# A change to a kernel

A Trainium2 kernel in raw Bass. Each change is traced through the code before it is run; then its result is given, and at the end why.

## The inputs

From the reference program:

~~~python
D_MODEL = 1024
BATCH = 1
SEQ = 1024
DEPTH = 1
DEC_BATCH = 1
DEC_SEQ = 512
PAST_LEN = 128
D_FF = 2816
N_HEADS_A = 8
N_KV_A = 2
HEAD_DIM_A = 64
GROUP_A = N_HEADS_A // N_KV_A
WINDOW = 128
BLOCK = 128
N_HEADS_B = 8
Q_LORA = 256
KV_LORA = 128
NOPE_B = 64
ROPE_B = 32
QK_DIM_B = NOPE_B + ROPE_B
V_DIM_B = 64
ROPE_THETA = 10000.0
EPS = 1e-6
A_Q = N_HEADS_A * HEAD_DIM_A
A_KV = N_KV_A * HEAD_DIM_A
IN_WIDTH = A_Q + 2 * A_KV + Q_LORA + KV_LORA + ROPE_B
MIX_WIDTH = N_HEADS_A * HEAD_DIM_A + N_HEADS_B * V_DIM_B
N_MOD = 9
kernel_name = "hymba_swa_mla_macaron_adaln_encoder"
_drawn_inputs = setup_inputs
def setup_inputs(seed: int = 0) -> dict:
    key = jax.random.key(seed)
    ks = jax.random.split(key, 32)
    f32 = jnp.float32
    def nrm(k, shape, std):
        return jax.random.normal(k, shape, f32) * std
    def gain(k, dim):
        return 1.0 + 0.02 * jax.random.normal(k, (DEPTH, dim), f32)
    L = DEPTH
    return {
        "x_prompt": nrm(ks[0], (BATCH, SEQ, D_MODEL), 1.0),
        "x_sample": nrm(ks[1], (DEC_BATCH, DEC_SEQ, D_MODEL), 1.0),
        "c_prompt": nrm(ks[2], (BATCH, D_MODEL), 1.0),
        "c_sample": nrm(ks[3], (DEC_BATCH, D_MODEL), 1.0),
        "ada_w": nrm(ks[4], (L, D_MODEL, N_MOD * D_MODEL), D_MODEL ** -0.5),
        "ada_b": nrm(ks[5], (L, N_MOD * D_MODEL), 0.02),
        "ffn1_norm": gain(ks[6], D_MODEL),
        "ffn1_wg": nrm(ks[7], (L, D_MODEL, D_FF), D_MODEL ** -0.5),
        "ffn1_wu": nrm(ks[8], (L, D_MODEL, D_FF), D_MODEL ** -0.5),
        "ffn1_wd": nrm(ks[9], (L, D_FF, D_MODEL), D_FF ** -0.5),
        "mix_norm": gain(ks[10], D_MODEL),
        "w_in": nrm(ks[11], (L, D_MODEL, IN_WIDTH), D_MODEL ** -0.5),
        "swa_q_norm": gain(ks[12], HEAD_DIM_A),
        "swa_k_norm": gain(ks[13], HEAD_DIM_A),
        "swa_sink": nrm(ks[14], (L, N_HEADS_A), 0.5),
        "mla_q_lora_norm": gain(ks[15], Q_LORA),
        "mla_w_uq": nrm(ks[16], (L, Q_LORA, N_HEADS_B * QK_DIM_B), Q_LORA ** -0.5),
        "mla_kv_lora_norm": gain(ks[17], KV_LORA),
        "mla_w_ukv": nrm(ks[18], (L, KV_LORA, N_HEADS_B * (NOPE_B + V_DIM_B)), KV_LORA ** -0.5),
        "mla_q_norm": gain(ks[19], QK_DIM_B),
        "mla_k_norm": gain(ks[20], QK_DIM_B),
        "w_out": nrm(ks[21], (L, MIX_WIDTH, D_MODEL), MIX_WIDTH ** -0.5),
        "ffn2_norm": gain(ks[22], D_MODEL),
        "ffn2_wg": nrm(ks[23], (L, D_MODEL, D_FF), D_MODEL ** -0.5),
        "ffn2_wu": nrm(ks[24], (L, D_MODEL, D_FF), D_MODEL ** -0.5),
        "ffn2_wd": nrm(ks[25], (L, D_FF, D_MODEL), D_FF ** -0.5),
        "final_norm": gain(ks[26], D_MODEL),
    }
def setup_inputs(seed=0):
    import zlib
    import numpy as np
    out = dict(_drawn_inputs(seed))
    spreads = {}
    factors = {'ffn1_norm': 6.682,
     'mix_norm': 8.0,
     'swa_q_norm': 8.0,
     'swa_k_norm': 8.0,
     'swa_sink': 8.0,
     'mla_q_lora_norm': 8.0,
     'mla_kv_lora_norm': 8.0,
     'mla_q_norm': 8.0,
     'mla_k_norm': 8.0,
     'ffn2_norm': 7.522,
     'final_norm': 2.823}
    for name, (base, spread) in spreads.items():
        noise = np.random.default_rng([zlib.crc32(name.encode()), seed]).standard_normal(out[name].shape)
        drawn = base * np.exp(spread * noise) if base else spread * noise
        out[name] = __import__('jax').numpy.asarray(drawn.astype(out[name].dtype))
    for name, factor in factors.items():
        out[name] = (out[name] * factor).astype(out[name].dtype)
    return out
~~~

## The kernel

This version passes the check below. Parts that the changes do not touch are left out, as marked.

~~~python
from contextlib import ExitStack
import concourse.bass as bass
import numpy as np
from concourse import mybir
F32 = mybir.dt.float32
F32R = mybir.dt.float32r
BF16 = mybir.dt.bfloat16
ALU = mybir.AluOpType
ACT = mybir.ActivationFunctionType
AX_X = mybir.AxisListType.X
P = 128
D = 1024
KD = D // P
S_PROMPT, S_SAMPLE = 1024, 512
TOK = S_PROMPT + S_SAMPLE
CH = 512
NCH = TOK // CH
NT = TOK // P
TPC = CH // P
F = 2816
FT = F // P
# ... lines 22 to 24 left out
HA, KVA, DA = 8, 2, 64
HB, NOPE, ROPE, VB = 8, 64, 32, 64
QKB = NOPE + ROPE
# ... lines 28 to 32 left out
ROW_KVL = ROW_QL + QL // P
ROW_QN = ROW_KVL + 1
# ... lines 35 to 41 stand in the diff
ADA_PER = (NJ - ADA_FIRST) // ADA_ITS
ADA_AT = (1, 3, 4, 7, 8, 9)
def build(nc, io):
    with ExitStack() as ctx:
        def sem(name):
            return ctx.enter_context(nc.semaphore(name))
        def sb(scope, name, shape, dt=F32):
            return scope.enter_context(nc.sbuf_tensor(name, shape, dt))
        PS = ctx.enter_context(nc.psum_tensor("PS", [P, 8, 512], F32))
        ident = sb(ctx, "ident", [P, P])
        ones = sb(ctx, "ones", [P, P])
        eps_col = sb(ctx, "eps_col", [P, 3])
        par = sb(ctx, "par", [P, NROW])
        mod = sb(ctx, "mod", [P, NJ, NCH])
# ... lines 56 to 61 stand in the diff
                if offset:
                    e.enter_context(nc.sbuf_tensor(f"pad_{items[0][0]}", [P, offset // 4], F32))
                return [e.enter_context(nc.sbuf_tensor(name, shape, dt)) for name, shape, dt in items]
        HW = 2 * KD * TOK * 4
# ... lines 66 to 89 left out
        sA = ExitStack()
# ... lines 91 to 98 stand in the diff
        sH.close()
        sS = ExitStack()
        sb(sS, "o_swa_hi", [P, KD // 2, TOK], F32R)
# ... lines 102 to 108 stand in the diff
        mbuf, esink, rden, mask, ident16, sink = placed(HW + 58560, [
            ("mbuf", [P, MR, QKB + 8], F32), ("esink", [P, MR, 4], F32), ("rden", [P, 2, 4], F32),
            ("mask", [P, 2, P], BF16), ("ident16", [P, P], BF16), ("sink", [P, HA], F32)])
        uq_hi, uq_lo, ukv_hi, ukv_lo, win_hi, win_lo = placed(0, [
            ("uq_hi", [P, 2, HB * QKB], F32R), ("uq_lo", [P, 2, HB * QKB], F32R),
            ("ukv_hi", [P, HB * (NOPE + VB)], F32R), ("ukv_lo", [P, HB * (NOPE + VB)], F32R),
            ("win_hi", [P, KD, W_IN], F32R), ("win_lo", [P, KD, W_IN], F32R)])
# ... lines 116 to 128 left out
        hn, qT_st, ht_hi, kT_st = placed(HW, [
            ("hn", [P, KD, P], F32), ("qT_st", [QKB, 2, HB, P], F32R), ("ht_hi", [P, KD, P], F32R),
            ("kT_st", [QKB, 2, HB, P], F32R)])
        rstd_m, gw_a, gw_b, rope_in, ropeb_in, tab_a, tab_bk, tab_bq, cT_hi, cT_lo = placed(HW + 24576, [
            ("rstd_m", [P, TOK], F32), ("gw_a", [P, 2, 2, DA], F32), ("gw_b", [P, 2, 2, ROPE], F32),
# ... lines 134 to 144 stand in the diff
        scr_sw = nc.dram_tensor("scr_sw", (NT, P, 2, 5 * P), F32, kind="Internal").ap()
# ... lines 146 to 152 stand in the diff
        mix_pieces += [(w_in[k * P:(k + 1) * P, :], win_in[:, k, :], win_hi[:, k, :], win_lo[:, k, :]) for k in range(KD)]
        N_MW = len(mix_pieces)
# ... lines 155 to 184 left out
        sq_used = sem("sq_used")
# ... lines 186 to 199 left out
        acc_done = sem("acc_done")
        ffn_done = sem("ffn_done")
        out_done = sem("out_done")
        class Steps:
            made = []
            def __init__(self, owner, name, *steps):
                self.sem, self.steps, self.owner, self.i = sem(name), steps, owner, 0
                Steps.made.append(self)
            def at(self, tile, step):
                return tile * len(self.steps) + (4 * len(self.steps) + self.steps.index(step) + 1)
            def tick(self, step):
                assert self.steps[self.i % len(self.steps)] == step, (step, self.i)
                self.i += 1
                return self.sem, 1
        def start_counts(eng, owner):
            for s in Steps.made:
                if s.owner == owner:
                    eng.sem_inc(s.sem, 4 * len(s.steps))
# ... lines 218 to 225 left out
        aM = Steps("act", "act_mla", "q_copied", "v_copied", "k_square", "q_root", "k_root")
        aT = Steps("act", "act_mla_T", "qT", "kT")
        aS = Steps("act", "act_swa_T", "swT")
# ... lines 229 to 235 stand in the diff
        gM = Steps("pool", "pool_mla", "table")
# ... lines 237 to 240 left out
        scores_done, exps_done, pv_done = sem("scores_done"), sem("exps_done"), sem("pv_done")
        acc_kept, out_back = sem("acc_kept"), sem("out_back")
        den_chain, rden_ready, o_scaled = sem("den_chain"), sem("rden_ready"), sem("o_scaled")
        o_turned, o_hi_done, o_lo_done = sem("o_turned"), sem("o_hi_done"), sem("o_lo_done")
        att_set, ones_rows = sem("att_set"), sem("ones_rows")
        mw_landed = [sem(f"mw_landed{i}") for i in range(N_MW)]
        mw_hi_ready, mw_ready = sem("mw_hi_ready"), sem("mw_ready")
        rope_landed, ropeb_landed, gains_landed = sem("rope_landed"), sem("ropeb_landed"), sem("gains_landed")
        ones_set = sem("ones_set")
        va_written, sw_written, vb_written = sem("va_written"), sem("sw_written"), sem("vb_written")
        mq_written, mk_written = sem("mq_written"), sem("mk_written")
        att_consts, swa_landed = sem("att_consts"), sem("swa_landed")
        k_landed, v_landed = [sem(f"k_landed{i}") for i in range(6)], [sem(f"v_landed{i}") for i in range(2)]
# ... lines 254 to 259 stand in the diff
        y_root, y_rstd, fgain_landed = sem("y_root"), sem("y_rstd"), sem("fgain_landed")
        y_written = [sem(f"y_written{i}") for i in range(YR)]
        block = ctx.enter_context(nc.Block())
        RS, WS, DS = 2, 3, 2
        NPAIR = FT // 2
# ... lines 265 to 514 left out
        NPP = KD // 2
# ... lines 516 to 788 left out
        def tok(u):
            return bass.ds(u * P, P)
# ... lines 791 to 813 left out
            pe.wait_ge(vM.sem, vM.at(u, "k_rope"))
# ... lines 815 to 880 left out
        def act_l(act, u):
            act.wait_ge(pL.sem, pL.at(u, "latent_T"))
            act.wait_ge(pM.sem, pM.at(u - 1, "kv"))
# ... lines 884 to 887 left out
        def act_m(act, u):
# ... lines 889 to 892 left out
            act.activation(q2, PS[:, 6:8, 0:384], ACT.Copy)
            act.activation(s2_, PS[:, 6:8, 0:384], ACT.Square).then_inc(*aM.tick("q_copied"))
# ... lines 895 to 901 stand in the diff
            act.activation(m_sq[:, :, 0:NOPE], kv[:, :, 0:NOPE], ACT.Square).then_inc(*aM.tick("k_square"))
            act.activation(st[:, 16:24], st[:, 16:24], ACT.Sqrt, bias=eps_col[:, 2:3]).then_inc(*aM.tick("q_root"))
        def act_k_root(act, u):
            act.wait_ge(vM.sem, vM.at(u, "k_sum"))
            act.activation(st[:, 24:32], st[:, 24:32], ACT.Sqrt, bias=eps_col[:, 0:1], scale=1.0 / QKB) \
               .then_inc(*aM.tick("k_root"))
        def act_t(act, u):
            act.wait_ge(pT_.sem, pT_.at(u, "qT"))
            act.wait_ge(mq_written, (u - 1) * 32 + 64)
            act.activation(qT_st[:, 0, :, :].rearrange("p (b h) t -> p b (h t)", b=2), PS[0:QKB, 4:6, :], ACT.Copy,
                           scale=par[0:QKB, ROW_QN:ROW_QN + 1]).then_inc(*aT.tick("qT"))
            act.wait_ge(pT_.sem, pT_.at(u, "kT"))
            act.wait_ge(mk_written, (u - 1) * 32 + 64)
            act.activation(kT_st[:, 0, :, :].rearrange("p (b h) t -> p b (h t)", b=2), PS[0:QKB, 6:8, :], ACT.Copy,
                           scale=par[0:QKB, ROW_KN:ROW_KN + 1]).then_inc(*aT.tick("kT"))
# ... lines 917 to 952 left out
            dve.wait_ge(vZ.sem, vZ.at(u, "rot2"))
# ... lines 954 to 956 left out
            dve.wait_ge(vZ.sem, vZ.at(u, "rot1"))
# ... lines 958 to 969 left out
        def dve_m(dve, u):
            dve.wait_ge(aM.sem, aM.at(u, "q_copied"))
            dve.tensor_reduce(st[:, 16:24], m_sq[:, :, :], AX_X, ALU.add).then_inc(*vM.tick("q_sum"))
            qr, m_t = qb_sb[:, :, NOPE:QKB], m_sq[:, :, NOPE:QKB]
            hd = ROPE // 2
            dve.wait_ge(vM.sem, vM.at(u, "q_sum"))
# ... lines 976 to 979 left out
            i.then_inc(*vM.tick("rot2"))
            dve.wait_ge(vM.sem, vM.at(u, "rot2"))
            dve.tensor_tensor(qr, qr, tab_bq[:, 0:1, :].to_broadcast([P, HB, ROPE]), ALU.mult).then_inc(*vM.tick("rot1"))
            dve.wait_ge(vM.sem, vM.at(u, "rot1"))
            dve.tensor_tensor(qr, qr, m_t, ALU.add).then_inc(*vM.tick("q_rope"))
        def dve_m_norm(dve, u):
            dve.wait_ge(aM.sem, aM.at(u, "q_root"))
            dve.reciprocal(st[:, 16:24], st[:, 16:24]).then_inc(*vM.tick("q_rstd"))
# ... lines 988 to 993 stand in the diff
            dve.tensor_scalar(st[:, 24:32], st[:, 24:32], krs[:, bass.ds(u, 1)], None, ALU.add) \
               .then_inc(*vM.tick("k_sum"))
        def dve_k(dve, u):
            dve.wait_ge(aM.sem, aM.at(u, "k_root"))
            dve.reciprocal(st[:, 24:32], st[:, 24:32]).then_inc(*vM.tick("k_rstd"))
            dve.wait_ge(vM.sem, vM.at(u, "k_rstd"))
            dve.wait_ge(gZ.sem, gZ.at(u, "kr2"))
            dve.wait_ge(pT_.sem, pT_.at(u - 1, "kT"))
            kv = PS[:, 4:6, :].rearrange("p b (h c) -> p (b h) c", c=NOPE + VB)
            rk = st[:, 24:32].unsqueeze(2)
            dve.tensor_tensor(kb_sb[:, :, 0:NOPE], kv[:, :, 0:NOPE], rk.to_broadcast([P, HB, NOPE]), ALU.mult)
            dve.tensor_tensor(kb_sb[:, :, NOPE:QKB], krr[:, bass.ds(u, 1), :].to_broadcast([P, HB, ROPE]),
                              rk.to_broadcast([P, HB, ROPE]), ALU.mult).then_inc(*vM.tick("k_rope"))
        def dve_t(dve, u):
            for i, (name, lo, st_, row, written) in enumerate((("qT", "q_lo", qT_st, ROW_QN, mq_written),
# ... lines 1009 to 1011 left out
                dve.scalar_tensor_tensor(out=st_[:, 1, :, :].rearrange("p (b h) t -> p b (h t)", b=2),
                                         in0=PS[0:QKB, 4 + 2 * i:6 + 2 * i, :], scalar=par[0:QKB, row:row + 1],
                                         in1=hi.bitcast(F32), op0=ALU.mult, op1=ALU.subtract).then_inc(*vT.tick(lo))
        def pool_x(pool, u):
            static = isinstance(u, int)
            pool.wait_ge(rstd_ready, NCH + u // TPC + 1 if static else 2 * NCH)
            if not (static and u == 0):
                pool.wait_ge(gN.sem, gN.at(u - 1, "h_lo"))
                pool.wait_ge(aN.sem, aN.at(u - 1, "h_hi"))
# ... lines 1021 to 1029 stand in the diff
            pool.wait_ge(aN.sem, aN.at(u, "h_hi"))
            pool.tensor_tensor(ht_lo[:, :, :], hn[:, :, :], ht_hi[:, :, :].bitcast(F32), ALU.subtract) \
                .then_inc(*gN.tick("h_lo"))
        def pool_z(pool, u):
            pool.wait_ge(rope_landed, u * 16 + 16)
            pool.wait_ge(vZ.sem, vZ.at(u - 1, "rot1"))
            pool.tensor_tensor(tab_a[:, :, :, :].rearrange("p s v d -> p s (v d)"), gw_a[:, :, :, :].rearrange("p s v d -> p s (v d)"),
                               rope_in[:, 0:2 * DA].unsqueeze(1).to_broadcast([P, 2, 2 * DA]), ALU.mult)
            pool.tensor_tensor(tab_bk[:, :, :].rearrange("p v d -> p (v d)"), gw_b[:, 1, :, :].rearrange("p v d -> p (v d)"),
                               rope_in[:, 2 * DA:], ALU.mult).then_inc(*gZ.tick("tables"))
# ... lines 1040 to 1052 left out
        def pool_m(pool, u):
            pool.wait_ge(ropeb_landed, u * 16 + 16)
            pool.wait_ge(vM.sem, vM.at(u - 1, "rot1"))
            pool.tensor_tensor(tab_bq[:, :, :].rearrange("p v d -> p (v d)"), gw_b[:, 0, :, :].rearrange("p v d -> p (v d)"),
                               ropeb_in[:, :], ALU.mult).then_inc(*gM.tick("table"))
        def sp_z(sp, u):
            sp.wait_ge(aZ.sem, aZ.at(u, "z_copied"))
            sp.dma_start(scr_va[bass.ds(u, 1)].rearrange("a p c -> p (a c)"), z_sb[:, 640:768]).then_inc(va_written, 16)
        def sp_rope(sp, u):
            sp.wait_ge(gZ.sem, gZ.at(u - 1, "tables"))
            sp.dma_start(rope_in[:, :], io["rope"][bass.ds(u, 1)].rearrange("a p d -> p (a d)")).then_inc(rope_landed, 16)
        def sp_ropeb(sp, u):
# ... lines 1065 to 1067 left out
        def sp_s(sp, u):
            sp.wait_ge(vS.sem, vS.at(u, "sw_lo"))
            sp.dma_start(scr_sw[bass.ds(u, 1)].rearrange("a p i c -> p (a i c)"),
# ... lines 1071 to 1084 stand in the diff
        def turns(eng, plan, done=()):
            lags = [lag for _, lag in plan]
            lo, hi = max(lags), NT + min(lags)
            for u in range(min(lags), lo):
                for stage, lag in plan:
                    if 0 <= u - lag < NT and (stage, u - lag) not in done:
                        stage(eng, u - lag)
            with eng.Fori(lo, hi) as u:
                for stage, lag in plan:
                    stage(eng, u - lag)
            for u in range(hi, NT + max(lags)):
                for stage, lag in plan:
                    if 0 <= u - lag < NT:
                        stage(eng, u - lag)
        def mix_pe(pe):
            pe.wait_ge(mw_ready, N_MW)
# ... lines 1101 to 1112 left out
        def mix_dma(sp):
            sp.wait_ge(w_ready, PER_FFN + RS)
            gain = {"a": (DA, ("swa_q_norm", "swa_k_norm"), gw_a, 0), "b": (ROPE, ("mla_q_norm", "mla_k_norm"), gw_b, NOPE)}
            for d, names, dst, c0 in gain.values():
                for s, name in enumerate(names):
                    g, hd = io[name][0, :], d // 2
# ... lines 1119 to 1125 stand in the diff
                self.u, self.kind, self.tile0, self.keys = u, kind, tile0, keys
                self.head, self.group, self.part, self.seq = head, group, part, seq
                self.nk = len(keys)
# ... lines 1129 to 1133 left out
                self.q, self.q_sem = (q_swa, q_swa_landed) if self.swa else (q_ring, q_landed)
        units = []
        seqs = ((0, S_PROMPT // P), (S_PROMPT // P, S_SAMPLE // P))
        for first, n in seqs:
            for tile in range(first, first + n):
                for g in range(KVA):
                    keys = [k for k in (tile - 1, tile, tile + 1) if first <= k < first + n]
                    units.append(Unit(len(units), "swa", tile, keys, group=g))
        N_SWA = len(units)
        for seq, (first, n) in enumerate(seqs):
# ... lines 1144 to 1146 left out
        NU = len(units)
        steps = [(un, t) for un in units for t in range(un.nk)]
        first_step, maxes_before = {}, {}
        for un in units:
            first_step[un.u] = sum(v.nk for v in units[:un.u])
            maxes_before[un.u] = sum(v.pieces for v in units[:un.u])
# ... lines 1153 to 1158 stand in the diff
            return head % 2 if seq == 0 else 2 + head % 4
        def k_cols(seq, head):
            n = (S_PROMPT, S_SAMPLE)[seq]
# ... lines 1162 to 1164 left out
        def q_count(u):
# ... lines 1166 to 1178 stand in the diff
                    c = (2 * piece + j) * P
# ... lines 1180 to 1204 left out
        def pe_scores(pe, un, t):
            i = first_step[un.u] + t
            if i >= 2:
                pe.wait_ge(exps_done, i - 1)
            out, key = PS[:, 2 + i % 2, :], un.keys[t]
            if t == 0:
                pe.wait_ge(m_row, un.u + 1)
            if un.swa:
                g = un.group
                pe.matmul(out, swa_ka[:, key, g, :], un.q[:, un.slot, 0, :], start=True, stop=False)
                mm = pe.matmul(out, swa_kb[0:DA + 1, key, g, :], un.q[0:DA + 1, un.slot, 1, :], start=False, stop=True)
                if key != un.tile0:
                    mm = pe.matmul(out.rearrange("p (h q) -> p h q", h=4), ident16[:, :],
                                   mask[:, int(key < un.tile0):int(key < un.tile0) + 1, :].to_broadcast([P, 4, P]),
                                   start=False, stop=True, skip_group_check=True)
            else:
                c = k_cols(un.seq, un.head) + t * P
                pe.matmul(out, k_hi[0:QKB + 1, c:c + P], un.q[0:QKB + 1, un.slot, 0, :], start=True, stop=False)
                pe.matmul(out, k_hi[0:QKB, c:c + P], un.q[0:QKB, un.slot, 1, :], start=False, stop=False)
                mm = pe.matmul(out, k_lo[0:QKB, c:c + P], un.q[0:QKB, un.slot, 0, :], start=False, stop=True)
# ... lines 1225 to 1240 stand in the diff
                pe.wait_ge(o_scaled, un.u)
            for q in range(4):
                mm = pe.transpose(PS[:, 5, q * VW:(q + 1) * VW], acc[0:VW, un.rd, q * P:(q + 1) * P], ident[0:VW, 0:VW])
            mm.then_inc(out_back, 1)
# ... lines 1245 to 1248 left out
        def pe_turn(pe, un):
            if un.u in turn_no:
                k, c0 = turn_no[un.u], o_cols(un)
                pe.wait_ge(o_scaled, un.u + 1)
                if k >= 1:
                    pe.wait_ge(o_lo_done, k)
                for i in range(2 if un.swa else 4):
                    mm = pe.transpose(PS[:, 7, i * P:(i + 1) * P], o_sb[:, c0 + i * P:c0 + (i + 1) * P], ident[:, :])
                mm.then_inc(o_turned, 1)
# ... lines 1258 to 1289 stand in the diff
            act.activation(un.q[r:r + 1, un.slot, which, :], PS[r:r + 1, 6, :], ACT.Copy, scale=-1.0).then_inc(m_row, 1)
        def act_sink(act, un):
            if un.swa:
                act.wait_ge(m_placed, un.u + 1)
                act.activation(esink[:, un.m_slot, :], esink[:, un.m_slot, :], ACT.Exp).then_inc(sink_exp, 1)
# ... lines 1295 to 1303 stand in the diff
                    PS[:, 7, 0:2 * P].rearrange("p (j c) -> p j c", j=2)
            return h[:, 4 + un.head // 2, un.tile0 * P:(un.tile0 + TPC) * P], PS[:, 7, :]
        def act_turn(act, un):
            if un.u in turn_no:
                act.wait_ge(o_turned, turn_no[un.u] + 1)
                dst, src = o_place(H_hi, un)
                act.activation(dst, src, ACT.Copy).then_inc(o_hi_done, 1)
        def act_acc(act, un):
            act.wait_ge(pv_done, last_step[un.u] + 1)
            if un.u >= 2:
                act.wait_ge(out_back, un.u - 1)
            act.activation(acc[0:VW, un.rd, :], PS[0:VW, 4, :], ACT.Copy).then_inc(acc_kept, 1)
        def attention_act(act):
            for un in units[0:2]:
                act_sink(act, un)
# ... lines 1319 to 1337 stand in the diff
            if un.u >= MR:
                dve.wait_ge(m_turned, un.u - MR + 1)
            m = mbuf[:, un.m_slot, QKB:QKB + 4]
            if not un.swa:
                dve.tensor_reduce(m[:, piece:piece + 1], PS[:, 0:un.nk // 4, :].rearrange("p b c -> p (b c)"), AX_X,
                                  ALU.max).then_inc(reds_done, 1)
                return
            dve.tensor_reduce(m[:, 2 * piece:2 * piece + 2], PS[:, 0:2, 0:un.nk * P], AX_X, ALU.max).then_inc(reds_done, 1)
            if piece == 1:
                m = m.rearrange("p (e j) -> p e j", e=2)
                sk = sink[:, 4 * un.group:4 * un.group + 4].rearrange("p (j e) -> p e j", e=2)
                dve.wait_ge(reds_done, a + 1)
                dve.tensor_tensor(m.bitcast(F32R), m, sk, ALU.max).then_inc(pair_chain, 1)
                dve.wait_ge(pair_chain, un.u + 1)
                dve.tensor_tensor(esink[:, un.m_slot, :].rearrange("p (e j) -> p e j", e=2), sk, m, ALU.subtract) \
                   .then_inc(m_placed, 1)
        def dve_scale(dve, un):
            dve.wait_ge(out_back, un.u + 1)
            out = PS[:, 5, 0:4 * VW].rearrange("p (q c) -> p q c", q=4)
            den = rden[:, un.rd, :]
            if un.swa:
                dve.wait_ge(sink_exp, un.u + 1)
                dve.tensor_tensor(den.unsqueeze(2), out[:, :, DA:DA + 1], esink[:, un.m_slot, :].unsqueeze(2), ALU.add) \
                   .then_inc(den_chain, 1)
                dve.wait_ge(den_chain, un.u + 1)
                dve.reciprocal(den, den).then_inc(rden_ready, 1)
            else:
                dve.reciprocal(den.unsqueeze(2), out[:, :, VB:VB + 1]).then_inc(rden_ready, 1)
            dve.wait_ge(rden_ready, un.u + 1)
            if un.u >= 2:
                dve.wait_ge(o_turned, turns_until(un.u - 2))
            c0 = o_cols(un)
            if un.swa:
                o = o_sb[:, c0:c0 + 2 * P].rearrange("p (j e d) -> p e j d", j=2, e=2)
                v = out.rearrange("p (e j) c -> p e j c", e=2)[:, :, :, 0:DA]
                by = den.rearrange("p (e j) -> p e j", e=2).unsqueeze(3).to_broadcast([P, 2, 2, DA])
            else:
                o = o_sb[:, c0:c0 + CH].rearrange("p (q e d) -> p q e d", q=4, e=2)[:, :, un.e, :]
# ... lines 1376 to 1381 stand in the diff
                hi, _ = o_place(H_hi, un)
                dve.tensor_tensor(dst, src, hi.bitcast(F32), ALU.subtract).then_inc(o_lo_done, 1)
        def attention_dve(dve):
            dve.wait_ge(att_set, 3)
            dve.wait_ge(att_consts, 32)
# ... lines 1387 to 1413 stand in the diff
            pool.memset(k_hi[QKB:QKB + 1, :].bitcast(F32), 1.0).then_inc(k_rows, 1)
            pool.wait_ge(k_rows, 1)
            pool.wait_ge(att_consts, 32)
# ... lines 1417 to 1422 stand in the diff
                hi = scr_sw[t0:t1, rows_, 0, 4 * P:5 * P].rearrange("t p c -> p t c")
                lo = scr_sw[t0:t1, rows_, 1, 4 * P:5 * P].rearrange("t p c -> p t c")
# ... lines 1425 to 1438 stand in the diff
        def load_q(sp, un):
            if un.u >= QR and units[un.u - QR].swa == un.swa:
                sp.wait_ge(scores_done, last_step[un.u - QR] + 1)
# ... lines 1442 to 1452 left out
        def attention_loads(sp):
# ... lines 1454 to 1458 left out
            def load_k(seq, head):
                first, n = seqs[seq]
                if seq == 0 and head >= 2:
                    sp.wait_ge(scores_done, last_step[unit_of(0, head - 2, 1).u] + 1)
                if seq == 1 and head < 4:
                    sp.wait_ge(scores_done, last_step[unit_of(0, 6 + head // 2, 1).u] + 1)
                if seq == 1 and head >= 4:
                    sp.wait_ge(scores_done, last_step[unit_of(1, head - 4, 0).u] + 1)
                c, slot = k_cols(seq, head), k_slot(seq, head)
                for dst, i in ((k_hi, 0), (k_lo, 1)):
                    sp.dma_start(dst[0:QKB, c:c + n * P].bitcast(F32),
                                 scr_kb[i, :, head, first * P:(first + n) * P]).then_inc(k_landed[slot], 16)
            def load_v(seq, pair):
                first, n = seqs[seq]
                job = seq * (HB // 2) + pair
# ... lines 1474 to 1481 stand in the diff
                    load_q(sp, units[un.u + QR])
                if un.u == 2 * QR:
# ... lines 1484 to 1489 stand in the diff
                    load_v(0, 0)
# ... lines 1491 to 1504 left out
        def wo_loads(sp):
            wo = io["w_out"][0].rearrange("(k p) n -> p k n", p=P)
            sp.wait_ge(scores_done, len(steps))
            for i in range(NCH * KD):
                m = i % KD
                if i >= RS:
# ... lines 1511 to 1516 stand in the diff
                act.wait_ge(wo_done, i - WS + 1)
            act.activation(W_hi[:, i % WS, :], raw[:, i % RS, :], ACT.Copy).then_inc(wo_hi, 1)
# ... lines 1519 to 1573 left out
        def wo_dve(dve):
            for i in range(NCH * KD):
# ... lines 1576 to 1579 left out
                if c > 0 and m == 5:
                    apply_dve(dve, 1, c - 1, (3, 6))
# ... lines 1582 to 1587 stand in the diff
            pair_up(dve, 2, NCH - 1, 1)
# ... lines 1589 to 1592 left out
        def y_turn(pe, t):
            pe.wait_ge(acc_done, DS + (2 * NPAIR - 1) * NCH * KD + (t // TPC + 1) * KD)
# ... lines 1595 to 1721 left out
~~~

## The check

Each version is built for the chip and then run in the instruction-level simulator with its race detector on. The run must end, and the outputs must be finite and agree with the reference within bounds. A version can fail by a data race, a semaphore race, a deadlock, NaN or inf, wrong values, a read of memory that it has not written, or a refusal by the build. The simulator fills memory that was never written with NaN and refuses most reads of bytes that still belong to an earlier tile.

## Change 1, to the kernel above

~~~diff
--- before.py
+++ after.py
@@ -35,7 +35,10 @@
 ROW_KN = ROW_QN + 1
 ROW_C = ROW_KN + 1
 NROW = ROW_C + 2 * KD
-QR, PR, MR = 4, 3, 5
+QR, MR = 4, 6
+ER, HR = 3, 4
+PV_LAG = 3
+VHL = 2 * VB + 2
 AR = 3
 ADA_FIRST = 3 * KD
 ADA_ITS = 8
@@ -56,6 +59,8 @@
         by_block = mod[:, :, :].rearrange("p (b r k) c -> p b r k c", b=3, r=3)
         hscale, hgate = by_block[:, :, 1, :, :], by_block[:, :, 2, :, :]
         silu_c = sb(ctx, "silu_c", [P, KD, 2])
+        with ExitStack() as sX:
+            XT_r = sb(sX, "XT_r", [P, KD, TOK], F32R)
         XT = sb(ctx, "XT", [P, KD, TOK])
         def placed(offset, items):
             with ExitStack() as e:
@@ -91,8 +96,7 @@
         q_ring = sb(sA, "q_ring", [P, QR, 2, CH], F32R)
         k_hi = sb(sA, "k_hi", [P, 2 * S_PROMPT], F32R)
         k_lo = sb(sA, "k_lo", [P, 2 * S_PROMPT], F32R)
-        vv = sb(sA, "vv", [P, 2, S_PROMPT // P, 2, VB + 2])
-        probs = sb(sA, "probs", [P, PR, CH])
+        vv = sb(sA, "vv", [P, 2, S_PROMPT // P, 2, VHL], F32R)
         acc = sb(sA, "acc", [P, 2, CH])
         o_sb = sb(sA, "o_sb", [P, 2 * CH])
         sA.close()
@@ -102,7 +106,7 @@
         swa_ka = sb(sS, "swa_ka", [P, NT, KVA, P], F32R)
         swa_kb = sb(sS, "swa_kb", [P, NT, KVA, P], F32R)
         sb(sS, "o_swa_lo", [P, KD // 2, TOK], F32R)
-        swa_v = sb(sS, "swa_v", [P, NT, KVA, DA + 2])
+        swa_v = sb(sS, "swa_v", [P, NT, KVA, DA + 2], F32R)
         q_swa = sb(sS, "q_swa", [P, QR, 2, CH], F32R)
         sS.close()
         mask3, = placed(HW + 24576, [("mask3", [P, 3, P], F32)])
@@ -134,11 +138,22 @@
             ("rope_in", [P, 2 * DA + 2 * ROPE], F32), ("ropeb_in", [P, 2 * ROPE], F32),
             ("tab_a", [P, 2, 2, DA], F32), ("tab_bk", [P, 2, ROPE], F32), ("tab_bq", [P, 2, ROPE], F32),
             ("cT_hi", [P, 3, P], F32R), ("cT_lo", [P, 3, P], F32R)])
-        z_sb, z_sq, sw_hl, qb_sb, kb_sb, vb_sb, ht_lo = placed(HW + 37888, [
+        z_sb, z_sq, sw_hl, qb_sb, kb_sb = placed(HW + 37888, [
             ("z_sb", [P, W_IN], F32), ("z_sq", [P, 5 * P], F32), ("sw_hl", [P, 2, 5 * P], F32R),
-            ("qb_sb", [P, HB, QKB], F32), ("kb_sb", [P, HB, QKB], F32), ("vb_sb", [P, HB, VB + 2], F32),
-            ("ht_lo", [P, KD, P], F32R)])
+            ("qb_sb", [P, HB, QKB], F32), ("kb_sb", [P, HB, QKB], F32)])
+        ht_lo, = placed(HW + 58560, [("ht_lo", [P, KD, P], F32R)])
         m_sq = kb_sb
+        vb_hl, vb_out = XT_r[:, :, 0:VHL], XT_r[:, :, 0:VHL].bitcast(F32)
+        def spare(k, i, at=XT_r):
+            return at[:, k, CH + i * CH:CH + (i + 1) * CH]
+        def e_slot(i):
+            return spare(4 + i % ER // 2, i % ER % 2, XT)
+        def p_hi(i):
+            return spare(i % HR // 2, i % 2)
+        def p_lo(i):
+            return spare(2 + i % HR // 2, i % 2)
+        def swa_raw(t0, t1, g, at=XT):
+            return at[:, 6 + g, CH + t0 * DA:CH + t1 * DA].rearrange("p (t c) -> p t c", c=DA)
         x_sqm, = placed(HW + 37888, [("x_sqm", [P, 2, 2, TOK], F32)])
         x_sqw = placed(HW, [("x_sqw0", [P, 2, CH], F32)]) + placed(HW + 12288, [("x_sqw1", [P, 2, CH], F32)])
         x_sqa, = placed(HW + 34816, [("x_sqa", [P, CH], F32)])
@@ -146,7 +161,8 @@
         scr_va = nc.dram_tensor("scr_va", (NT, P, KVA * DA), F32, kind="Internal").ap()
         scr_qb = nc.dram_tensor("scr_qb", (2, QKB, HB, TOK), F32, kind="Internal").ap()
         scr_kb = nc.dram_tensor("scr_kb", (2, QKB, HB, TOK), F32, kind="Internal").ap()
-        scr_vb = nc.dram_tensor("scr_vb", (NT, P, HB * (VB + 2)), F32, kind="Internal").ap()
+        scr_vb = nc.dram_tensor("scr_vb", (NT, P, HB * VHL), F32, kind="Internal").ap()
+        scr_xt = nc.dram_tensor("scr_xt", (NT, P, KD, P), F32, kind="Internal").ap()
         w_in, w_uq, w_ukv = io["w_in"][0], io["mla_w_uq"][0], io["mla_w_ukv"][0]
         mix_pieces = [(w_uq.rearrange("(k p) c -> p k c", p=P), uq_in[:, :, :], uq_hi[:, :, :], uq_lo[:, :, :]),
                       (w_ukv, ukv_in[:, :], ukv_hi[:, :], ukv_lo[:, :])]
@@ -229,7 +245,7 @@
         vS = Steps("dve", "dve_swa_T", "sw_lo")
         vZ = Steps("dve", "dve_proj", "c_rstd", "ckv", "sums", "qk_rstd", "qk_normed", "rot2", "rot1", "qk")
         vL = Steps("dve", "dve_latent", "cT_lo")
-        vM = Steps("dve", "dve_mla", "q_sum", "rot2", "rot1", "q_rope", "q_rstd", "q_normed", "k_red", "k_sum", "k_rstd", "k_rope")
+        vM = Steps("dve", "dve_mla", "q_sum", "rot2", "rot1", "q_rope", "q_rstd", "q_normed", "v_lo", "k_red", "k_sum", "k_rstd", "k_rope")
         vT = Steps("dve", "dve_mla_T", "q_lo", "k_lo")
         gN = Steps("pool", "pool_norm", "x", "h_lo")
         gZ = Steps("pool", "pool_proj", "tables", "kr1", "kr2")
@@ -254,6 +270,9 @@
         q_landed = [sem(f"q_landed{i}") for i in range(QR)]
         q_swa_landed = [sem(f"q_swa_landed{i}") for i in range(QR)]
         swa_last, k_rows = sem("swa_last"), sem("k_rows")
+        xt_kept, xt_front, xt_back = sem("xt_kept"), sem("xt_front"), sem("xt_back")
+        swa_v_landed, swa_v_hi, swa_v_ready = sem("swa_v_landed"), sem("swa_v_hi"), sem("swa_v_ready")
+        p_hi_done, p_lo_done = sem("p_hi_done"), sem("p_lo_done")
         wo_landed = [sem(f"wo_landed{i}") for i in range(2)]
         wo_hi, wo_ready, wo_done, wo_added = sem("wo_hi"), sem("wo_ready"), sem("wo_done"), sem("wo_added")
         y_turned, y_scaled, y_summed = sem("y_turned"), sem("y_scaled"), sem("y_summed")
@@ -895,7 +914,8 @@
             act.wait_ge(pM.sem, pM.at(u, "kv"))
             act.wait_ge(vb_written, (u - 1) * 16 + 32)
             kv = PS[:, 4:6, :].rearrange("p b (h c) -> p (b h) c", c=NOPE + VB)
-            act.activation(vb_sb[:, :, 0:VB], kv[:, :, NOPE:NOPE + VB], ACT.Copy).then_inc(*aM.tick("v_copied"))
+            act.wait_ge(xt_kept, 32)
+            act.activation(vb_hl[:, :, 0:VB], kv[:, :, NOPE:NOPE + VB], ACT.Copy).then_inc(*aM.tick("v_copied"))
         def act_m_roots(act, u):
             kv = PS[:, 4:6, :].rearrange("p b (h c) -> p (b h) c", c=NOPE + VB)
             act.wait_ge(vM.sem, vM.at(u, "q_sum"))
@@ -988,6 +1008,10 @@
             dve.wait_ge(vM.sem, vM.at(u, "q_rstd"))
             dve.tensor_tensor(qb_sb[:, :, :], qb_sb[:, :, :], st[:, 16:24].unsqueeze(2).to_broadcast([P, HB, QKB]), ALU.mult) \
                .then_inc(*vM.tick("q_normed"))
+            kv = PS[:, 4:6, :].rearrange("p b (h c) -> p (b h) c", c=NOPE + VB)
+            dve.wait_ge(aM.sem, aM.at(u, "v_copied"))
+            dve.tensor_tensor(vb_hl[:, :, VB + 2:VHL], kv[:, :, NOPE:NOPE + VB], vb_hl[:, :, 0:VB].bitcast(F32),
+                              ALU.subtract).then_inc(*vM.tick("v_lo"))
             dve.wait_ge(aM.sem, aM.at(u, "k_square"))
             dve.tensor_reduce(st[:, 24:32], m_sq[:, :, 0:NOPE], AX_X, ALU.add).then_inc(*vM.tick("k_red"))
             dve.wait_ge(vM.sem, vM.at(u, "k_red"))
@@ -1021,9 +1045,9 @@
             pool.tensor_tensor(hn[:, :, :], XT[:, :, tok(u)], rstd_m[:, None, tok(u)].to_broadcast([P, KD, P]), ALU.mult) \
                 .then_inc(*gN.tick("x"))
         def pool_ones(pool, u):
-            if isinstance(u, int) and u == 0:
-                pool.wait_ge(sq_used, 2 * NCH * NPP + 2)
-                pool.memset(vb_sb[:, :, VB:VB + 2], 1.0).then_inc(ones_set, 1)
+            if isinstance(u, int) and u == 1:
+                pool.wait_ge(xt_kept, 16)
+                pool.memset(vb_out[:, :, VB:VB + 2], 1.0).then_inc(ones_set, 1)
         def pool_n(pool, u):
             if isinstance(u, int) and u == 0:
                 pool.wait_ge(ffn_steps, down_step(0, NPAIR - 1, NCH * KD - 1))
@@ -1071,14 +1095,20 @@
                          sw_hl[:, :, :].rearrange("p i c -> p (i c)").bitcast(F32)).then_inc(sw_written, 16)
         def sp_m(sp, u):
             sp.wait_ge(ones_set, 1)
-            sp.wait_ge(aM.sem, aM.at(u, "v_copied"))
-            sp.dma_start(scr_vb[bass.ds(u, 1)].rearrange("a p c -> p (a c)"), vb_sb[:, :, :].rearrange("p h d -> p (h d)")) \
+            sp.wait_ge(vM.sem, vM.at(u, "v_lo"))
+            sp.dma_start(scr_vb[bass.ds(u, 1)].rearrange("a p (h d) -> (a p) h d", d=VHL), vb_out) \
               .then_inc(vb_written, 16)
         def sp_t(sp, u):
             for st_, scr, lo, written in ((qT_st, scr_qb, "q_lo", mq_written), (kT_st, scr_kb, "k_lo", mk_written)):
                 sp.wait_ge(vT.sem, vT.at(u, lo))
                 for i in range(2):
                     sp.dma_start(scr[i, :, :, tok(u)], st_[:, i, :, :].bitcast(F32)).then_inc(written, 16)
+        def sp_keep(sp, u):
+            if isinstance(u, int) and u == 0:
+                sp.wait_ge(acc_done, DS + NPAIR * NCH * KD)
+            else:
+                sp.wait_ge(xt_kept, u * 16)
+            sp.dma_start(scr_xt[bass.ds(u, 1)].rearrange("a p k c -> p (a k) c"), XT[:, :, tok(u)]).then_inc(xt_kept, 16)
         def sp_swa(sp, u):
             if isinstance(u, int) and u == NT - 1:
                 swa_loads(sp)
@@ -1119,7 +1149,7 @@
                     sp.dma_start(dst[:, s, 0, :], g[c0:c0 + d].partition_broadcast(P)).then_inc(gains_landed, 16)
                     sp.dma_start(dst[:, s, 1, 0:hd], g[c0 + hd:c0 + d].partition_broadcast(P)).then_inc(gains_landed, 16)
                     sp.dma_start(dst[:, s, 1, hd:d], g[c0:c0 + hd].partition_broadcast(P)).then_inc(gains_landed, 16)
-            turns(sp, [(sp_rope, 0), (sp_ropeb, 1), (sp_swa, 1), (sp_m, 2), (sp_t, 2), (sp_s, 1), (sp_z, 0)])
+            turns(sp, [(sp_rope, 0), (sp_ropeb, 1), (sp_swa, 1), (sp_m, 2), (sp_t, 2), (sp_s, 1), (sp_z, 0), (sp_keep, 0)])
         VW = DA + 2
         class Unit:
             def __init__(self, u, kind, tile0, keys, head=0, group=0, part=0, seq=0):
@@ -1153,6 +1183,9 @@
         last_step = {un.u: first_step[un.u] + un.nk - 1 for un in units}
         turns_out = [un for un in units if un.swa or un.e == 1]
         turn_no = {un.u: i for i, un in enumerate(turns_out)}
+        def done_at(u):
+            return last_step[u] + 2 * PV_LAG
+        N_ALL = len(steps) + 11
         def turns_until(u):
             return sum(1 for un in turns_out if un.u <= u)
         def k_slot(seq, head):
@@ -1166,13 +1199,19 @@
             return sum(48 if v.swa else 16 for v in units[:u + 1] if v.slot == u % QR and v.swa == units[u].swa)
         def v_job(un):
             return un.seq * (HB // 2) + un.head // 2
+        def maxes_at(i):
+            if i >= len(steps) or steps[i][0].u + 2 >= NU:
+                return []
+            (un, t), ahead = steps[i], units[steps[i][0].u + 2]
+            return [(ahead, piece) for piece in range(ahead.pieces)
+                    if t == (piece + 4 if un.nk == 8 else min(piece, un.nk - 1))]
         def pe_max(pe, un, piece):
             a = maxes_before[un.u] + piece
             if a >= 1:
                 pe.wait_ge(reds_done, a)
             pe.wait_ge(un.q_sem[un.slot], q_count(un.u))
             if un.swa and NT - 1 in un.keys:
-                pe.wait_ge(swa_last, 16 * 8)
+                pe.wait_ge(swa_last, 16 * 6)
             if un.swa:
                 k0, n, g = un.keys[0], un.nk, un.group
                 for j in range(2):
@@ -1225,16 +1264,21 @@
             mm.then_inc(scores_done, 1)
         def pe_values(pe, un, t):
             i = first_step[un.u] + t
-            pe.wait_ge(exps_done, i + 1)
-            if t == 0 and un.u >= 1:
-                pe.wait_ge(acc_kept, un.u)
+            pe.wait_ge(p_lo_done, i + 1)
             if un.swa:
-                v = swa_v[:, un.keys[t], un.group, :]
+                key = un.keys[t]
+                pe.wait_ge(swa_v_ready, 1 + int(key == NT - 1))
+                v_hi, v_lo = swa_v[:, key, un.group, :], swa_raw(key, key + 1, un.group, XT_r)[:, 0, :]
             else:
                 job = v_job(un)
                 pe.wait_ge(v_landed[job % 2], 16 * (job // 2 + 1))
-                v = vv[:, job % 2, t, un.e, :]
-            pe.matmul(PS[0:VW, 4, :], v, probs[:, i % PR, :], start=(t == 0), stop=(t == un.nk - 1)).then_inc(pv_done, 1)
+                v_hi, v_lo = vv[:, job % 2, t, un.e, 0:VW], vv[:, job % 2, t, un.e, VW:VHL]
+            first, last = t == 0, t == un.nk - 1
+            if first and un.u >= 1:
+                pe.wait_ge(acc_kept, un.u)
+            pe.matmul(PS[0:VW, 4, :], v_hi, p_hi(i), start=first, stop=False)
+            pe.matmul(PS[0:VB, 4, :], v_lo, p_hi(i), start=False, stop=False)
+            pe.matmul(PS[0:VW, 4, :], v_hi, p_lo(i), start=False, stop=last).then_inc(pv_done, 1)
         def pe_back(pe, un):
             pe.wait_ge(acc_kept, un.u + 1)
             if un.u >= 1:
@@ -1258,32 +1302,27 @@
         def attention_pe(pe):
             pe.wait_ge(att_set, 3)
             pe.wait_ge(ones_rows, 2)
-            pe.wait_ge(swa_landed, 16 * 8)
+            pe.wait_ge(swa_landed, 16 * 6)
             for un in units[0:2]:
                 for piece in range(un.pieces):
                     pe_max(pe, un, piece)
             pe_max_turn(pe, units[0])
-            for i, (un, t) in enumerate(steps):
-                pe_scores(pe, un, t)
-                if t == 0 and un.u >= 2:
-                    pe_back(pe, units[un.u - 2])
-                if t == 0 and un.u + 1 < NU:
+            for i in range(N_ALL):
+                if i < len(steps):
+                    un, t = steps[i]
+                    pe_scores(pe, un, t)
+                for v in units:
+                    if i == done_at(v.u):
+                        pe_back(pe, v)
+                if i < len(steps) and t == 0 and un.u + 1 < NU:
                     pe_max_turn(pe, units[un.u + 1])
-                if i >= 2:
-                    pe_values(pe, *steps[i - 2])
-                if t == 1 and un.u >= 3:
-                    pe_turn(pe, units[un.u - 3])
-                if un.u + 2 < NU:
-                    ahead = units[un.u + 2]
-                    for piece in range(ahead.pieces):
-                        if t == (piece + 4 if un.nk == 8 else min(piece, un.nk - 1)):
-                            pe_max(pe, ahead, piece)
-            for un, t in steps[-2:]:
-                pe_values(pe, un, t)
-            for un in units[-2:]:
-                pe_back(pe, un)
-            for un in units[-3:]:
-                pe_turn(pe, un)
+                if PV_LAG <= i < len(steps) + PV_LAG:
+                    pe_values(pe, *steps[i - PV_LAG])
+                for v in units:
+                    if i == done_at(v.u) + 2:
+                        pe_turn(pe, v)
+                for ahead, piece in maxes_at(i):
+                    pe_max(pe, ahead, piece)
         def act_max_row(act, un):
             act.wait_ge(m_turned, un.u + 1)
             r, which = (DA, 1) if un.swa else (QKB, 0)
@@ -1295,9 +1334,14 @@
         def act_exp(act, un, t):
             i = first_step[un.u] + t
             act.wait_ge(scores_done, i + 1)
-            if i >= PR:
-                act.wait_ge(pv_done, i - PR + 1)
-            act.activation(probs[:, i % PR, :], PS[:, 2 + i % 2, :], ACT.Exp).then_inc(exps_done, 1)
+            if i >= ER:
+                act.wait_ge(p_lo_done, i - ER + 1)
+            act.activation(e_slot(i), PS[:, 2 + i % 2, :], ACT.Exp).then_inc(exps_done, 1)
+        def act_p_hi(act, i):
+            act.wait_ge(exps_done, i + 1)
+            if i >= HR:
+                act.wait_ge(pv_done, i - HR + 1)
+            act.activation(p_hi(i), e_slot(i), ACT.Copy).then_inc(p_hi_done, 1)
         def o_place(h, un):
             if un.swa:
                 return h[:, 2 * un.group:2 * un.group + 2, un.tile0 * P:(un.tile0 + 1) * P], \
@@ -1319,19 +1363,21 @@
             act_max_row(act, units[0])
             act.wait_ge(va_written, 16 * (NT + 1))
             act.wait_ge(sw_written, 16 * (NT + 1))
-            for un, t in steps:
-                act_exp(act, un, t)
-                if t == 0 and un.u + 1 < NU:
-                    act_max_row(act, units[un.u + 1])
-                if t == 1 and un.u >= 1:
-                    act_acc(act, units[un.u - 1])
-                if t == 1 and un.u >= 3:
-                    act_turn(act, units[un.u - 3])
-                if t == un.nk - 1 and un.u + 2 < NU:
-                    act_sink(act, units[un.u + 2])
-            act_acc(act, units[-1])
-            for un in units[-3:]:
-                act_turn(act, un)
+            for i in range(N_ALL):
+                for v in units:
+                    if i == last_step[v.u] + PV_LAG + 1:
+                        act_acc(act, v)
+                if i < len(steps):
+                    un, t = steps[i]
+                    act_exp(act, un, t)
+                    if t == 0 and un.u + 1 < NU:
+                        act_max_row(act, units[un.u + 1])
+                    act_p_hi(act, i)
+                    if t == un.nk - 1 and un.u + 2 < NU:
+                        act_sink(act, units[un.u + 2])
+                for v in units:
+                    if i == done_at(v.u) + 3:
+                        act_turn(act, v)
         def dve_max(dve, un, piece):
             a = maxes_before[un.u] + piece
             dve.wait_ge(maxes_done, a + 1)
@@ -1376,6 +1422,8 @@
                 v, by = out[:, :, 0:VB], den.unsqueeze(2).to_broadcast([P, 4, VB])
             dve.tensor_tensor(o, v, by, ALU.mult).then_inc(o_scaled, 1)
         def dve_turn(dve, un):
+            if un.u == 0:
+                dve.wait_ge(vb_written, 16 * (NT + 1))
             if un.u in turn_no:
                 dve.wait_ge(o_hi_done, turn_no[un.u] + 1)
                 dst, src = o_place(H_lo, un)
@@ -1387,27 +1435,20 @@
             for un in units[0:2]:
                 for piece in range(un.pieces):
                     dve_max(dve, un, piece)
-            for un in units:
-                ahead = units[un.u + 2].pieces if un.u + 2 < NU else 0
-                if un.swa:
-                    for piece in range(ahead):
-                        dve_max(dve, units[un.u + 2], piece)
-                if un.u >= 2:
-                    dve_scale(dve, units[un.u - 2])
-                if un.u >= 3:
-                    dve_turn(dve, units[un.u - 3])
-                if not un.swa:
-                    for piece in range(ahead):
-                        dve_max(dve, units[un.u + 2], piece)
-            for un in units[-2:]:
-                dve_scale(dve, un)
-            for un in units[-3:]:
-                dve_turn(dve, un)
+            for i in range(N_ALL):
+                for v in units:
+                    if i == done_at(v.u):
+                        dve_scale(dve, v)
+                for v in units:
+                    if i == done_at(v.u) + 4:
+                        dve_turn(dve, v)
+                for ahead, piece in maxes_at(i):
+                    dve_max(dve, ahead, piece)
         def attention_pool(pool):
             pool.wait_ge(pZ.sem, pZ.at(NT - 1, "z"))
             pool.memset(mbuf[:, :, :], 0.0).then_inc(att_set, 1)
             pool.wait_ge(att_set, 1)
-            pool.memset(swa_v[:, :, :, DA:VW], 1.0).then_inc(att_set, 1)
+            pool.memset(swa_v[:, :, :, DA:VW].bitcast(F32), 1.0).then_inc(att_set, 1)
             pool.wait_ge(att_set, 2)
             pool.memset(swa_kb[DA:DA + 1, :, :, :].rearrange("p t g c -> p (t g c)").bitcast(F32), 1.0).then_inc(att_set, 1)
             pool.wait_ge(att_set, 3)
@@ -1417,6 +1458,25 @@
             pool.tensor_copy(ident16[:, :], ident[:, :]).then_inc(ones_rows, 1)
             pool.wait_ge(ones_rows, 1)
             pool.tensor_copy(mask[:, :, :], mask3[:, 0:2, :]).then_inc(ones_rows, 1)
+            swa_v_split(pool, 0, NT - 1)
+            for i, (un, t) in enumerate(steps):
+                if un.swa and un.tile0 == NT - 2 and un.group == 0 and t == 0:
+                    swa_v_split(pool, NT - 1, NT)
+                pool.wait_ge(p_hi_done, i + 1)
+                if i >= HR:
+                    pool.wait_ge(pv_done, i - HR + 1)
+                pool.tensor_tensor(p_lo(i), e_slot(i), p_hi(i).bitcast(F32), ALU.subtract).then_inc(p_lo_done, 1)
+        def swa_v_split(pool, t0, t1):
+            no = int(t0 > 0)
+            pool.wait_ge(swa_v_landed, 32 * (no + 1))
+            for g in range(KVA):
+                i = pool.tensor_copy(swa_v[:, t0:t1, g, 0:DA], swa_raw(t0, t1, g))
+            i.then_inc(swa_v_hi, 1)
+            pool.wait_ge(swa_v_hi, no + 1)
+            for g in range(KVA):
+                raw_ = swa_raw(t0, t1, g)
+                i = pool.tensor_tensor(swa_raw(t0, t1, g, XT_r), raw_, swa_v[:, t0:t1, g, 0:DA].bitcast(F32), ALU.subtract)
+            i.then_inc(swa_v_ready, 1)
         def swa_tiles(sp, t0, t1, landed):
             for g in range(KVA):
                 rows_ = slice(g * DA, (g + 1) * DA)
@@ -1425,14 +1485,15 @@
                 sp.dma_start(swa_ka[0:DA, t0:t1, g, :].bitcast(F32), hi).then_inc(landed, 16)
                 sp.dma_start(swa_ka[DA:P, t0:t1, g, :].bitcast(F32), lo).then_inc(landed, 16)
                 sp.dma_start(swa_kb[0:DA, t0:t1, g, :].bitcast(F32), hi).then_inc(landed, 16)
-                sp.dma_start(swa_v[:, t0:t1, g, 0:DA], scr_va[t0:t1, :, g * DA:(g + 1) * DA].rearrange("t p c -> p t c")) \
-                  .then_inc(landed, 16)
+                sp.dma_start(swa_raw(t0, t1, g), scr_va[t0:t1, :, g * DA:(g + 1) * DA].rearrange("t p c -> p t c")) \
+                  .then_inc(swa_v_landed, 16)
         def swa_loads(sp):
             sp.wait_ge(pZ.sem, pZ.at(NT - 1, "z"))
             sp.wait_ge(va_written, 16 * NT)
             sp.wait_ge(sw_written, 16 * NT)
             sp.dma_start(sink[:, :], io["swa_sink"][0, :].partition_broadcast(P)).then_inc(att_consts, 16)
             sp.dma_start(mask3[:, :, :], io["mask"]).then_inc(att_consts, 16)
+            sp.wait_ge(xt_kept, 16 * NT)
             swa_tiles(sp, 0, NT - 1, swa_landed)
             for un in units[0:QR]:
                 load_q(sp, un)
@@ -1474,8 +1535,8 @@
                 if job >= 2:
                     before = (seq, pair - 2) if pair >= 2 else (0, pair + 2)
                     sp.wait_ge(pv_done, last_step[unit_of(before[0], 2 * before[1] + 1, seqs[before[0]][1] // TPC - 1).u] + 1)
-                sp.dma_start(vv[:, job % 2, 0:n, :, :].rearrange("p t e c -> p t (e c)"),
-                             scr_vb[first:first + n, :, pair * 2 * VW:(pair + 1) * 2 * VW]
+                sp.dma_start(vv[:, job % 2, 0:n, :, :].rearrange("p t e c -> p t (e c)").bitcast(F32),
+                             scr_vb[first:first + n, :, pair * 2 * VHL:(pair + 1) * 2 * VHL]
                              .rearrange("t p c -> p t c")).then_inc(v_landed[job % 2], 16)
             for un in units:
                 if un.u + QR < NU:
@@ -1484,6 +1545,8 @@
                     sp.wait_ge(mq_written, 32 * (NT + 1))
                     sp.wait_ge(mk_written, 32 * (NT + 1))
                     sp.wait_ge(vb_written, 16 * (NT + 1))
+                    for t in range(2):
+                        sp.dma_start(XT[:, :, tok(t)], scr_xt[t]).then_inc(xt_front, 16)
                     sp.wait_ge(ones_rows, 2)
                     load_k(0, 0)
                     load_k(0, 1)
@@ -1511,6 +1574,11 @@
                     sp.wait_ge(wo_ready, i - RS + 1)
                 sp.dma_start(raw[:, i % RS, :].rearrange("p (k m) -> p k m", k=KD), wo[:, :, m * P:(m + 1) * P]) \
                   .then_inc(wo_landed[i % RS], 16)
+                if 1 <= i <= KD:
+                    if i == 1:
+                        sp.wait_ge(pv_done, len(steps))
+                    sp.dma_start(XT[:, i - 1, CH:TOK].rearrange("p (t c) -> p t c", c=P),
+                                 scr_xt[TPC:NT, :, i - 1, :].rearrange("t p c -> p t c")).then_inc(xt_back, 16)
         def wo_split_hi(act, i):
             act.wait_ge(wo_landed[i % RS], 16 * (i // RS + 1))
             if i >= WS:
@@ -1582,6 +1650,10 @@
                 if c > 0 and m == 6:
                     apply_dve(dve, 1, c - 1, (6, KD + 1))
                 dve.wait_ge(wo_done, i + 1)
+                if i == 0:
+                    dve.wait_ge(xt_front, 32)
+                if c == 1:
+                    dve.wait_ge(xt_back, 16 * (m + 1))
                 xt = XT[:, m, c * CH:(c + 1) * CH]
                 dve.scalar_tensor_tensor(out=xt, in0=PS[:, i % WOB, :], scalar=hgate[:, 1, m, c:c + 1], in1=xt,
                                          op0=ALU.mult, op1=ALU.add).then_inc(wo_added, 1)
~~~

### Trace

1. The hunks in order, without judgement.
- Constants: `QR, MR = 4, 6`, `ER, HR = 3, 4`, `PV_LAG = 3`, `VHL = 130`; `PR` goes.
- `XT_r` (F32R) is opened and closed just before `XT`, so both names cover the same bytes.
- `vv` widens to 130 columns in F32R; `probs` goes; `swa_v` becomes F32R.
- `vb_sb` goes; `ht_lo` is placed at HW+58560; `vb_hl`, `e_slot`, `p_hi`, `p_lo` and `swa_raw` become views of XT.
- `scr_vb` widens, `scr_xt` is new, step `v_lo` joins vM, and semaphores `xt_kept`, `xt_front`, `xt_back`, `swa_v_*`, `p_hi_done`, `p_lo_done` appear.
- Mix phase: ACT and DVE write `vb_hl`, Pool sets the ones at `u == 1`, SP waits for `v_lo`, and `sp_keep` saves XT.
- Attention: loops run over `N_ALL`; there are three value matmuls per step; Pool makes `p_lo` and splits `swa_v`.
- Loads: raw swa V goes into XT, XT is restored in two parts, and `wo_dve` waits on `xt_front` and `xt_back`.

2. Space and aliases. HW = 2·8·1536·4 = 98304. From 37888 the old list is 4736+2560+5120+3072+3072 = 18560, ending at 56448; `vb_sb` took 2112, so `ht_lo` was already at 58560. sA is now 16384+8192+8192+16640+4096+4096 = 57600, up from 55552. If it starts at HW (that line is left out), it ends below `mbuf` at 58560. The `mbuf` group is 2496+96+32+512+256+32 = 3424 bytes, inside the 4096 of `ht_lo`, which the wait for z of tile NT-1 frees. Closed on those terms.

3. Does moving `acc` and `o_sb` expose mix buffers? `acc` is now 49408..53504 over `sw_hl`, `qb_sb` and the start of `kb_sb`; `o_sb` is over `kb_sb`. ACT waits `sw_written, 16 * (NT + 1)` and `pv_done`, and PE issues its values after all its mix transposes. `vv` (32768..49408) is filled at unit 8, after `vb_written` and after `load_q` waits on scores that need ACT to have passed that `sw_written` wait. Closed.

4. XT slots. `e_slot`: k 4, 4, 5. `p_hi`: k 0, 0, 1, 1. `p_lo`: k 2, 2, 3, 3. Each holds 512 columns in 512..1536. `swa_raw`: k 6 and 7, columns 512..1280. They are disjoint. `vb_hl` is columns 0..129: hi 0..63, ones 64..65, lo 66..129. HB = KD = 8, so the shapes match `scr_vb`.

5. Saving XT. `sp_keep(0)` waits `DS + NPAIR * NCH * KD`, the end of the first FFN by the same formula as `y_turn`. Each later keep waits `u * 16`, so one DMA is in flight and the waits for 16, 32 and 16*NT are exact. The last keep is in SP turn 11; `swa_loads` is in turn 12. Could ACT's wait for 32 hang, or could `vb_hl` overwrite tile 1 before `pool_x(1)` reads it? The engine plans are left out. `pool_ones` at u = 1 also needs a static turn from that plan. Nothing printed shows a failure.

6. PSUM banks 4 and 5 in the mix. DVE `v_lo` and ACT `k_square` both read them; the Trainium skill's PSUM page counts read against read as a collision. DVE first waits `aM.at(u, "q_root")`, and ACT ticks q_root after k_square. That wait orders the reads.

7. Attention rings. exp(i) waits for `p_lo_done` i-2, so slot i%3 has been read. p_hi(i) and p_lo(i) wait `pv_done` i-3, so slot i%4 is free. For i = 4: exp needs p_lo(1), and p_hi needs pv(0), issued in PE turn 3. Values run at i-3 and wait `p_lo_done, i + 1`. In bank 4 the first matmul of a unit waits `acc_kept`; v_lo adds to rows 0..63 that v_hi opened.

8. Do the new loops deadlock? With last step L, values(L) is in PE turn L+3, `act_acc` in L+4, back and scale in L+6, PE turn L+8, ACT turn L+9, DVE turn L+10. With nk = 2 the next unit's PE turn is also L+10 and needs `o_lo_done`; DVE's own scale in L+10 needs `pe_back`, which precedes it on PE. The last DVE turn is at len+9, below len+11. No cycle.

9. Operand types. `v_hi`, `v_lo`, `p_hi` and `p_lo` are all F32R, written by ACT, Pool, DVE or a bitcast DMA of values rounded earlier. Pool's operands are all in SBUF. `swa_v` ones precede `att_set` 3.

10. Restoring XT, front. Two DMAs on `xt_front` are issued after all `vb_written`, and DVE waits for 32, their total. Closed.

11. Restoring XT, back. SP, for i = 1..8, issues `XT[:, i - 1, CH:TOK]` with `.then_inc(xt_back, 16)`. The destination is free: `pv_done, len(steps)` covers every probability read. Between two such DMAs SP waits only `wo_ready, i - RS + 1`; nothing waits on `xt_back`. DVE does `if c == 1: dve.wait_ge(xt_back, 16 * (m + 1))`: 16 at i = 8, 32 at i = 9, up to 128 at i = 15. Does anything prove the k = 0 DMA complete when the count is 16? DVE's `wo_done, 9` implies the wo load for i = 8 landed, hence seven restores were issued, but not landed.

12. The DMA page of the Trainium skill says completion is not FIFO per issuing engine, and that two DMAs in flight on one semaphore can satisfy a wait before the first has fully landed. So `>= 16` can be met by increments from k = 1..7 while XT[:, 0, 512:1024] is incomplete. Only m = 7, waiting for 128, is exact. Other streams avoid this: `xt_kept` serialises itself, and `mw_landed`, `wo_landed` and `y_written` have one semaphore per piece or slot.

13. The same question for `swa_v_landed`. `swa_tiles(0, NT-1)` gives 32, and Pool waits 32, then 64. The other swa loads use `landed`, separate for the two calls (`swa_landed`, `swa_last`), while V shares one semaphore. The second call and any wait before it are left out, so this remains possible only.

14. Weighing. Rings, banks, space and loop order close on the printed lines. The `xt_back` waits for partial counts over eight unordered DMAs form a semaphore race in the code on every schedule, whether or not data arrives late; the possible `swa_v_landed` race would be of the same kind and earlier. The data race on XT follows from the same wait. The forecast is a report of a semaphore race.

Verdict before the run: it fails with a semaphore race (chance of passing: 27 in 100).

### Result

The version passed the check.

## Why change 1 passed

A near version failed with a data race:

~~~text
RaceCondition: Single-core race (core 0)
WRITE(vb_hl) without proper synchronization with prior op READ(win_lo) which is PE instruction #5041, but this WRITE is only synchronized with PE instructions through #5037.
Prior Instruction I-3332 :  PE Matmult out=[dt.float32@PS_set:[[4096, 128], [1, 512]]] in=[dt.float32r@win_lo_set:[[9472, 128], [1, 512]], dt.float32r@ht_hi_set:[[1024, 128], [1, 128]]] start_tensor_calc=False stop_tensor_calc=False tile_size=(128, 128) tile_position=(0, 0) 
Current Instruction I-15550 :  PL Memset wait:S[mw_ready]>=10 out=[dt.float32@vb_hl_set+64:[[1040, 128], [130, 8], [1, 2]]] mode=Const constant=1065353216  update:S[ones_set]++1
~~~

From that version to this one (the hunks that bear on the fault; 2 others are left out):

~~~diff
--- before.py
+++ after.py
@@ -144,5 +144,5 @@
         ht_lo, = placed(HW + 58560, [("ht_lo", [P, KD, P], F32R)])
         m_sq = kb_sb
-        vb_hl, = placed(58368, [("vb_hl", [P, HB, VHL], F32R)])
+        vb_hl, vb_out = XT_r[:, :, 0:VHL], XT_r[:, :, 0:VHL].bitcast(F32)
         def spare(k, i, at=XT_r):
             return at[:, k, CH + i * CH:CH + (i + 1) * CH]
@@ -915,4 +915,5 @@
             act.wait_ge(vb_written, (u - 1) * 16 + 32)
             kv = PS[:, 4:6, :].rearrange("p b (h c) -> p (b h) c", c=NOPE + VB)
+            act.wait_ge(xt_kept, 32)
             act.activation(vb_hl[:, :, 0:VB], kv[:, :, NOPE:NOPE + VB], ACT.Copy).then_inc(*aM.tick("v_copied"))
         def act_m_roots(act, u):
@@ -1045,7 +1046,7 @@
                 .then_inc(*gN.tick("x"))
         def pool_ones(pool, u):
-            if isinstance(u, int) and u == 0:
-                pool.wait_ge(mw_ready, N_MW)
-                pool.memset(vb_hl[:, :, VB:VB + 2].bitcast(F32), 1.0).then_inc(ones_set, 1)
+            if isinstance(u, int) and u == 1:
+                pool.wait_ge(xt_kept, 16)
+                pool.memset(vb_out[:, :, VB:VB + 2], 1.0).then_inc(ones_set, 1)
         def pool_n(pool, u):
             if isinstance(u, int) and u == 0:
@@ -1107,4 +1107,6 @@
             if isinstance(u, int) and u == 0:
                 sp.wait_ge(acc_done, DS + NPAIR * NCH * KD)
+            else:
+                sp.wait_ge(xt_kept, u * 16)
             sp.dma_start(scr_xt[bass.ds(u, 1)].rearrange("a p k c -> p (a k) c"), XT[:, :, tok(u)]).then_inc(xt_kept, 16)
         def sp_swa(sp, u):
@@ -1544,4 +1546,6 @@
                     sp.wait_ge(mk_written, 32 * (NT + 1))
                     sp.wait_ge(vb_written, 16 * (NT + 1))
+                    for t in range(2):
+                        sp.dma_start(XT[:, :, tok(t)], scr_xt[t]).then_inc(xt_front, 16)
                     sp.wait_ge(ones_rows, 2)
                     load_k(0, 0)
@@ -1647,4 +1651,6 @@
                     apply_dve(dve, 1, c - 1, (6, KD + 1))
                 dve.wait_ge(wo_done, i + 1)
+                if i == 0:
+                    dve.wait_ge(xt_front, 32)
                 if c == 1:
                     dve.wait_ge(xt_back, 16 * (m + 1))
~~~

The easiest break was the home of `vb_hl`. The code decides: a buffer may be overwritten by another engine only after the last reader of those bytes has been waited for.

The near version used `placed(58368, ...)`. Before `win_lo`, the list holds 6144+6144+4096+4096+37888 = 58368 bytes, so `vb_hl` lay on its start. Its memset waited for `mw_ready`, which counts prepared weights, while PE was still reading them. The message names that pair: I-15550 against PE's read of `win_lo` in I-3332.

Now `vb_hl` is columns 0..129 of each XT row: tile 0 and two columns of tile 1. `sp_keep` saves those tiles first. The memset at columns 64..65 waits `xt_kept, 16`, and ACT waits `xt_kept, 32`. DVE's columns 66..129 follow through `v_copied`. The wait `u * 16` keeps one save in flight, so both counts are exact. SP reloads both tiles on `xt_front` after all `vb_written`, and DVE waits for 32 before adding into XT.

The likely reason that the `xt_back` waits also hold is the output-projection weight loads, treated below. No run isolates that.

The trace in hindsight. The forecast was wrong. Steps 11, 12 and 14 fail. Step 11 rightly found that `wo_done, 9` implies the weight load of i = 8 landed, with seven restores issued before it, then said "but not landed".

It did not apply the DMA page's sentence that a semaphore increment lands only after every earlier write from that SDMA engine, across queues. Both DMAs have 128 partitions outermost, which by that page gives 16 engines each. The full count of load 8 therefore covers restores k = 0..6, and m = 7 waits for 128. The page's non-FIFO warning concerns a later DMA on fewer engines. `xt_back, 16` alone would be inexact, but it does not stand alone, so step 14's "on every schedule" is false. The chip was not run.

Step 5 asked about overwriting tile 1 but never followed DVE's `v_lo` through `v_copied` to `xt_kept, 32`; that closes the save. Step 13 was only a possibility, and the run reported nothing there.

To carry over. When several DMAs share a semaphore and a wait takes a partial count, also check what the consumer's other waits imply, such as a later full-count DMA on the same queue and all 16 engines. When scratch moves onto a live buffer, find the wait on that buffer's last reader, not on its producer.
